# A change to a kernel

A Trainium2 kernel in raw Bass. Each change is traced through the code before it is run; then its result is given, and at the end why.

## The inputs

From the reference program:

~~~python
D_MODEL = 1024
BATCH = 1
SEQ = 1024
DEPTH = 2
GRID_W = 64
CTX_LEN = 256
HEAD_DIM = 64
NA_HEADS = 6
NA_WIN_ROWS = 8
NA_WIN_COLS = 16
GQA_HEADS = 6
GQA_KV_HEADS = 2
Q_BLOCK = 128
ROPE_THETA = 10000.0
HG_HEADS = 4
HG_CHUNK = 64
LB_FLOOR = 1e-30
WA = NA_HEADS * HEAD_DIM
WB = GQA_HEADS * HEAD_DIM
WKV = GQA_KV_HEADS * HEAD_DIM
WC = HG_HEADS * HEAD_DIM
MIX_WIDTH = WA + WB + WC
COL_LAYOUT = (('a_k', WA), ('a_v', WA), ('b_k', WKV), ('b_v', WKV), ('c_f', WC), ('c_b', WC), ('c_i', WC),
              ('a_q', WA), ('b_q', WB), ('c_q', WC), ('c_g', WC))
KEY_SIDE_COLS = 2 * WA + 2 * WKV + 3 * WC
IN_COLS = KEY_SIDE_COLS + WA + WB + 2 * WC
D_FF = 2816
CONV_W = 3
N_MOD = 6
DEEPNORM_ALPHA = (2.0 * DEPTH) ** 0.25
DEEPNORM_BETA = (8.0 * DEPTH) ** -0.25
LN_EPS = 1e-6
RMS_EPS = 1e-6
kernel_name = 'hybrid_natten_gqa_hgrn2_dit_block'
_drawn_inputs = setup_inputs
def setup_inputs(seed: int = 0) -> dict:
    key = jax.random.key(seed)
    ks = jax.random.split(key, 21)
    def nrm(k, shape, scale):
        return jax.random.normal(k, shape, jnp.float32) * scale
    D = D_MODEL
    return {
        'x': nrm(ks[0], (BATCH, SEQ, D), 1.0),
        'c': nrm(ks[1], (BATCH, D), 1.0),
        'ctx': nrm(ks[2], (BATCH, CTX_LEN, D), 1.0),
        'c_ctx': nrm(ks[3], (D,), 1.0),
        'w_ada': nrm(ks[4], (DEPTH, D, N_MOD * D), 0.5 * D ** -0.5),
        'b_ada': nrm(ks[5], (DEPTH, N_MOD * D), 0.02),
        'w_in': nrm(ks[6], (DEPTH, D, IN_COLS), D ** -0.5),
        'w_out': nrm(ks[7], (DEPTH, MIX_WIDTH, D), DEEPNORM_BETA * MIX_WIDTH ** -0.5),
        'na_rpb': nrm(ks[8], (DEPTH, NA_HEADS, 2 * NA_WIN_ROWS - 1, 2 * NA_WIN_COLS - 1), 0.1),
        'q_norm': 1.0 + nrm(ks[9], (DEPTH, HEAD_DIM), 0.02),
        'k_norm': 1.0 + nrm(ks[10], (DEPTH, HEAD_DIM), 0.02),
        'hg_lower_bound': 1.0 + nrm(ks[11], (DEPTH, 2, WC), 0.1),
        'hg_norm': 1.0 + nrm(ks[12], (DEPTH, HEAD_DIM), 0.02),
        'ln1_g': 1.0 + nrm(ks[13], (DEPTH, D), 0.02),
        'ln1_b': nrm(ks[14], (DEPTH, D), 0.02),
        'w_up': nrm(ks[15], (DEPTH, D, 2 * D_FF), D ** -0.5),
        'conv_w': nrm(ks[16], (DEPTH, CONV_W, 2 * D_FF), CONV_W ** -0.5),
        'conv_b': nrm(ks[17], (DEPTH, 2 * D_FF), 0.02),
        'w_down': nrm(ks[18], (DEPTH, D_FF, D), DEEPNORM_BETA * D_FF ** -0.5),
        'ln2_g': 1.0 + nrm(ks[19], (DEPTH, D), 0.02),
        'ln2_b': nrm(ks[20], (DEPTH, D), 0.02),
    }
def setup_inputs(seed=0):
    import zlib
    import numpy as np
    out = dict(_drawn_inputs(seed))
    spreads = {}
    factors = {'ctx': 6.899,
     'c_ctx': 3.063,
     'b_ada': 5.545,
     'na_rpb': 64.0,
     'q_norm': 23.527,
     'k_norm': 21.982,
     'hg_lower_bound': 8.0,
     'hg_norm': 51.434,
     'conv_b': 8.0}
    for name, (base, spread) in spreads.items():
        noise = np.random.default_rng([zlib.crc32(name.encode()), seed]).standard_normal(out[name].shape)
        drawn = base * np.exp(spread * noise) if base else spread * noise
        out[name] = jnp.asarray(drawn.astype(out[name].dtype))
    for name, factor in factors.items():
        out[name] = (out[name] * factor).astype(out[name].dtype)
    return out
~~~

## The kernel

This version passes the check below. Parts that the changes do not touch are left out, as marked.

~~~python
from contextlib import ExitStack
from functools import partial
import concourse.bass as bass
from concourse import mybir
P = 128
D = 1024
KT = D // P
LAT, CTX = 1024, 256
T = LAT + CTX
NT, NTL = T // P, LAT // P
DEPTH = 2
GRID_W, ROWS = 64, LAT // 64
# ... lines 13 to 15 left out
D_FF = 2816
FT = D_FF // P
# ... lines 18 to 28 left out
CHUNK = 64
# ... lines 30 to 32 left out
STRIP_W = 8
NEAR_W = 3 * STRIP_W
def strips(p):
    first, last = max(p - 1, 0), min(p + 1, NTL - 1)
# ... lines 37 to 63 left out
N_EARLY = (8, 0)
# ... lines 65 to 71 left out
    l, which = STAGES[st]
# ... lines 73 to 76 left out
    l, which = STAGES[st]
# ... lines 78 to 87 left out
    for p, (first, many) in enumerate(stat_groups(nq)):
# ... lines 89 to 98 left out
LN_EXP_SET = "natural_log_exp_and_others"
# ... lines 100 to 102 left out
    def on(self, instruction, by=1):
# ... lines 104 to 119 left out
FAST_FROM = {DEPTH - 1: 6}
HALF = LAT // 2
# ... lines 122 to 220 left out
def build(nc, x, c, ctx, c_ctx, w_ada, b_ada, w_in, w_out, na_rpb, q_norm, k_norm, hg_lower_bound, hg_norm,
# ... lines 222 to 229 left out
    with ExitStack() as stack:
# ... lines 231 to 233 left out
        psum = stack.enter_context(nc.psum_tensor("psum", [P, 8, 512], F32))
# ... lines 235 to 242 left out
        H, O, W = 0, 8 * KT * T, 12 * KT * T
        G = W + 6 * KT * P * 4
        C = G + 51200
        h_hi = place("h_hi", [KT, T], H, F32R)
        h_lo = place("h_lo", [KT, T], H + 4 * KT * T, F32R)
# ... lines 248 to 287 left out
        def g(name, shape, at_float, dtype=F32):
            return place(name, shape, G + 4 * at_float, dtype)
# ... lines 290 to 324 left out
        S = mod_rows
# ... lines 326 to 400 left out
        fast_f = FAST_FROM[fast_l]
        N_FAST = FT - fast_f
        half_w = 12 * KT * P
        ring_at = W + half_w * (plan.tile["up", fast_l, fast_f - 1, 0] % 2)
        pair_at = W + half_w * (1 - plan.tile["up", fast_l, fast_f - 1, 0] % 2)
        f_gate = g("f_gate", [LAT], 0)
        up_u = g("up_u", [2, LAT], LAT)
        t_one = g("t_one", [4, HALF], LAT)
        taken = g("taken", [3, HALF], 3 * LAT)
        up_raw = [place("up_raw0", [2, KT * P], pair_at), g("up_raw1", [2, KT * P], 3 * LAT + 3 * HALF)]
        t4_lo = g("t4_lo", [4, HALF], 5 * LAT + 3 * HALF, F32R)
        up_sums = g("up_sums", [2, HALF], 7 * LAT + 3 * HALF)
        t_scratch = g("t_scratch", [HALF], 8 * LAT + 3 * HALF)
        up_ops = [place(f"up_op{n}", [2, HALF], ring_at + 8 * HALF * n if n < 3 else pair_at + 16 * HALF, F32R) for n in range(4)]
        t2_hi, t2_lo, t3_hi, t3_lo, t4_hi = [place(f"t_part{n}", [4, HALF], O + 16 * HALF * n, F32R) for n in range(5)]
# ... lines 416 to 419 left out
            return x.rearrange("p (k n) -> p k n", n=P)
        def in_w(n, at_):
# ... lines 422 to 427 stand in the diff
        f2_raw = [place(f"f2_raw{n}", [HALF], O + 12 * HALF * n) for n in range(N_F2)]
        f2_hi = [place(f"f2_hi{n}", [HALF], O + 12 * HALF * n + 4 * HALF, F32R) for n in range(N_F2)]
        f2_lo = [place(f"f2_lo{n}", [HALF], O + 12 * HALF * n + 8 * HALF, F32R) for n in range(N_F2)]
# ... lines 431 to 469 left out
        def freed(*key):
            if key in plan.third:
                return s["freed_third"], plan.third[key] + 1
            n = plan.use[key]
            return s[f"freed{n % 2}"], n // 2 + 1
# ... lines 475 to 479 left out
        def final(i):
            return psum[:, 2 * (i % 4):2 * (i % 4) + 2, :].rearrange("p b n -> p (b n)")
# ... lines 482 to 487 left out
        Y_BANK, Z_BANK = 3 * gate_slot, 3 * gate_slot + 1
        def x_bank(i):
            return 6 + i % 2
# ... lines 491 to 562 left out
        def _(sp):
# ... lines 564 to 569 left out
            def load_weights(n):
# ... lines 571 to 578 left out
                if kind == "out":
                    cols = w_out[l][:, P * a:P * a + P]
# ... lines 581 to 620 left out
            def load_residual(l, m):
                cols = slice(P * m, P * m + P)
# ... lines 623 to 632 left out
            def feed_forward_loads(l):
# ... lines 634 to 636 left out
                def load_up(i):
                    if i == 1:
                        sp.wait_ge(*full("F", l, fast_f - 1, 1))
                    elif i >= 2:
                        sp.wait_ge(s["op_ready"], 7 * (i - 1))
# ... lines 642 to 645 left out
                def load_down(n):
                    if n == 1:
                        sp.wait_ge(s["op_ready"], 7 * N_FAST)
                    elif 2 <= n < N_W2:
                        sp.wait_ge(s["prod_done"], 7 * N_FAST)
# ... lines 651 to 654 left out
                def load_f(n):
                    group, k = divmod(n, FT)
                    if n < 2:
                        sp.wait_ge(s["prod_done"], 7 * (N_FAST - 1) + 3)
                    elif n < N_F2:
                        sp.wait_ge(s["prod_done"], 7 * N_FAST)
# ... lines 661 to 663 left out
                    sp.dma_start(f2_raw[n % N_F2][:], f_mid[k][:, HALF * group:HALF * group + HALF])\
                      .then_inc(s[f"f2_landed{n % N_F2}"], 16)
                weights_up_to("up", l, 1, 1)
# ... lines 667 to 676 stand in the diff
                    store(fast_f + i - 1)
                    if i + 2 < N_FAST:
                        load_up(i + 2)
                    if i == N_FAST - 2:
# ... lines 681 to 686 left out
                sp.wait_ge(s["r_stored"], 2 * 16 * KT)
# ... lines 688 to 692 left out
                store(FT - 1)
                ln_in.on(sp.dma_start(n_g, spread(ln2_g[l]).rearrange("p (k n) -> p k n", n=P)), 16)
                ln_in.on(sp.dma_start(n_b, spread(ln2_b[l]).rearrange("p (k n) -> p k n", n=P)), 16)
# ... lines 696 to 703 stand in the diff
                    weights_up_to("in", l, COL["a_q"] + P * r)
                    if (l, r) == (0, 0):
# ... lines 706 to 708 left out
                    if r == 0:
                        for qr in range(ROWS):
                            row = ROWS - 1 - qr
                            at_ = 0 if row < ROWS // 2 else GRID_W // 2
# ... lines 713 to 719 left out
                        if l:
                            sp.wait_ge(s["hk_ready"], KT + 4)
                            sp.wait_ge(s["r_stored"], 16 * KT)
# ... lines 723 to 736 left out
                def load_late(j):
                    m, a = late_tiles(l)[j]
                    behind = j if j < N_EARLY[l] else j - 2 if j >= N_EARLY[l] + 3 else 0
                    if behind:
                        sp.wait_ge(s["late_used"], first_late + behind)
# ... lines 742 to 780 left out
        def _(pool):
# ... lines 782 to 790 left out
            def split_up_to(*tile):
                end = plan.tile[tile] + 1
                for n in range(done[0], end):
                    split_tile(n)
                done[0] = end
# ... lines 796 to 805 left out
            def fast_weights():
                one, two = up_sums[:, 0], up_sums[:, 1]
                for i in range(N_FAST):
                    raw = up_raw[(i + 1) % 2]
                    a11, a12, a21, a22 = [raw[:, n // 2, HALF * (n % 2):HALF * (n % 2) + HALF] for n in range(4)]
                    def low(j, whole):
                        n = 7 * i + j
                        pool.wait_ge(s["op_hi"], n + 1)
                        pool.tensor_tensor(up_ops[n % 4][:, 1], whole, up_ops[n % 4][:, 0].bitcast(F32), ALU.subtract)\
                            .then_inc(s["op_ready"], 1)
                    pool.wait_ge(s[f"raw_landed{(i + 1) % 2}"], AGAIN + 32 * (i // 2 + 1))
                    if i:
                        pool.wait_ge(s["op_ready"], 7 * i)
                    pool.tensor_tensor(one, a21, a22, ALU.add).then_inc(s["sum_done"], 1)
# ... lines 820 to 837 stand in the diff
                    pool.wait_ge(s["w2_hi"], n + 1)
                    if n == 1:
                        pool.wait_ge(s["prod_done"], 7 * N_FAST)
                    pool.tensor_tensor(lo, raw, hi.bitcast(F32), ALU.subtract).then_inc(s["w2_ready"], 1)
            for l in range(DEPTH):
                if l:
                    split_up_to("in", l, COL["a_v"])
                    odd_products(2 * l - 1, [("in", l, COL["a_q"])])
                split_up_to("in", l, C_PARTS[0][1])
                pool.wait_ge(s["khi_ready"], l + 1)
                pool.tensor_tensor(k_lo[:], b_k[:], k_hi[l][:].bitcast(F32), ALU.subtract).then_inc(s["klo_ready"], 1)
# ... lines 849 to 855 stand in the diff
                    split_up_to("down", l, NPAIR - 1, 1)
        @block.tensor
        def _(pe):
            def wait(token):
                if token is not None and token[1] > 0:
                    pe.wait_ge(*token)
# ... lines 862 to 1278 left out
            def phase_c(l):
# ... lines 1280 to 1320 left out
                def att(n, tile):
# ... lines 1322 to 1330 left out
                    def product(head, b):
                        rows_ = slice(HD * head, HD * head + HD)
                        for c in range(2):
                            dst = acc[CHUNK * c:CHUNK * c + CHUNK, second * head + CHUNK * b:second * head + CHUNK * b + CHUNK]
                            t = P * b + CHUNK * c
                            if n == 0:
                                for a in (KF, KB):
                                    last = pe.matmul(dst, c_x[rows_, tile, a, t:t + CHUNK], c_x[rows_, tile, QF, t:t + CHUNK],
                                                     start=(a == KF), stop=(a == KB))
                            else:
                                h = STEPS[n - 1]
                                last = pe.matmul(dst, c_ko[rows_, tile, t:t + CHUNK],
                                                 alternate(tile, QB, QF, h, rows_, t, CHUNK), start=True, stop=True)
                        return last
# ... lines 1345 to 1353 left out
                def added(k):
# ... lines 1355 to 1359 left out
                    def product(half, at_):
                        b, c = ((at_ + NTL) % NT, half) if way == 0 else (NT - 1 - at_, 1 - half)
                        rows_ = slice(CHUNK * c, CHUNK * c + CHUNK)
                        for head in range(2):
                            to = slice(HD * head, HD * head + HD)
                            v = slice(P * tile + HD * head, P * tile + HD * head + HD)
                            last = pe.matmul(acc[to, 7 * P * half + CHUNK * at_:7 * P * half + CHUNK * at_ + CHUNK],
                                             c_kd[rows_, k % 2, b, to], c_v[rows_, b, v], start=True, stop=True)
                        return last
                    fill(two_halves(NT, product, True), *key)
                def outputs(tile, amid={}):
# ... lines 1371 to 1376 left out
                    def product(c, b):
                        rows_ = slice(CHUNK * c, CHUNK * c + CHUNK)
                        for head in range(2):
                            v = slice(P * tile + HD * head, P * tile + HD * head + HD)
                            bank = (head, (second * c + CHUNK * b) // 512)
                            last = pe.matmul(at_(head, c, b), c_v[rows_, b, v], c_att[rows_, tile, head, b, :],
                                             start=bank not in begun, stop=False)
                            begun.add(bank)
                            if b == nq - 1:
                                done.append(bank_order.on(last))
                        return last
# ... lines 1388 to 1436 left out
            def phase_o(l, last_mean_squares):
# ... lines 1438 to 1456 left out
                for m in range(KT):
# ... lines 1458 to 1467 left out
                        wait((s["set_taken"], 4 * l + 1))
                        statistics(2 * l, 0)
# ... lines 1470 to 1480 stand in the diff
                                             stop=k == KT // 2 - 1 and pass_ == 2, skip_group_check=not begins)
                    last.then_inc(s["prod_done"], 1)
                def tokens(rows_, half):
                    cols = slice(HALF * half, HALF * half + HALF)
                    return h_hi[:, rows_, cols], h_lo[:, rows_, cols]
                low, high = slice(0, KT // 2), slice(KT // 2, KT)
                wait((s["x1b_taken"], len(pieces(NT)) * 2 * l + 2 * len(pieces(q_tiles(l))) + 2))
                for i in range(N_FAST):
# ... lines 1489 to 1506 stand in the diff
            def down_by_token(l):
                def free_banks(i):
                    if Z_BANK in (2 * i, 2 * i + 1):
                        wait((s["u_done"], 3 * N_FAST))
                    elif Y_BANK in (2 * i, 2 * i + 1):
                        wait((s["u_done"], 3 * (N_FAST - 1) + 1))
                    if i == 3:
                        wait((s["snap_done"], 4 * N_FAST))
                def part(n, i, begins, closes):
                    tokens = slice(P * i, P * i + P)
# ... lines 1517 to 1529 left out
                for group in range(2):
                    for k in range(FT - LAST_STEPS):
# ... lines 1532 to 1534 left out
                        for i in range(4):
                            if k == 0 and group:
                                wait((s["y_freed"], i + 1))
# ... lines 1538 to 1551 left out
            def phase_f(l):
# ... lines 1553 to 1561 left out
                            gemm(("up", l, f, half), ("F", l, f, half), groups(l), between=moments_at if (f, half) == (2, 0) else {})
                    fast_up(l)
                    return down_by_token(l)
                for i in range(NPAIR + 1):
# ... lines 1566 to 1569 left out
                                    gemm(("up", l, f, half), ("F", l, f, half), groups(l),
                                         between=moments_at if (f, half) == (2, 0) else {})
# ... lines 1572 to 1575 left out
                    if i:
                        wait((s["a_ready"], nth("ff", l, 2 * i - 1)))
                        for q in range(2):
                            for m in range(4 * q, 4 * q + 4):
# ... lines 1580 to 1586 left out
                                def down(parts, **more):
                                    return gemm(("down", l, i - 1, q), ("Y", l, i - 1, m), parts, kt=2, col=P * (m % 4),
                                                x_hi=f_hi[:, (i - 1) % 2], x_lo=f_lo[:, (i - 1) % 2], **more)
# ... lines 1590 to 1609 left out
        def _(dve):
            own = Signal(s["dve_step"])
            def step(ins):
                token = own.on(ins)
                dve.wait_ge(*token)
                return token
            def also(ins):
                return own.on(ins)
# ... lines 1618 to 1620 left out
            def say(name, ins):
                ins.then_inc(s[name], 1)
# ... lines 1623 to 1637 left out
            def take_modulation_rows(first, many=1):
                cols = slice(P * first, P * (first + many))
# ... lines 1640 to 1663 left out
            def normed(dst, src, key):
                mean, r = mean_of(key)
# ... lines 1666 to 1861 left out
                def tt(out_, a, b, op):
                    step(dve.tensor_tensor(out_, a, b, op))
# ... lines 1864 to 2162 left out
            def phase_o(l):
# ... lines 2164 to 2177 left out
                if l:
                    residual_gains(2 * l - 1)
                    for n in range(2):
                        dve.wait_ge(*freed("old", l, n))
# ... lines 2182 to 2209 left out
                for k in range(5, KT):
                    last = raw_low(2 * l, k)
# ... lines 2212 to 2230 stand in the diff
                raw = w2[n % N_W2][0]
                dve.wait_ge(s[f"w2_landed{n % N_W2}"], AGAIN + 16 * (n // N_W2 + 1))
                if n == 0:
                    dve.wait_ge(s["gates_spread"], 2)
                say("w2_gated", dve.tensor_tensor(raw, raw, gate_row, ALU.mult))
            def low_tokens(n):
                dve.wait_ge(s["f2_hi"], n + 1)
# ... lines 2238 to 2249 stand in the diff
                    last_norm(i)
                for k in range(2):
                    dve.wait_ge(s[f"x1_stored{k}"], 16 * NTL // 2)
                return s["x1_ready"], NTL
            def phase_f(l):
# ... lines 2255 to 2257 left out
                def residual(k):
                    w = P * q_tiles(l)
                    x = y_chan[:, k, 0:w]
                    dve.wait_ge(s["x1b_taken"], moments_spread)
                    step(dve.tensor_tensor(x, x, x1_b[0][:, 0:w], ALU.mult))
                    say("xn_ready", dve.tensor_tensor(x, x, x1_b[1][:, 0:w], ALU.subtract))
                def conv(f, half):
# ... lines 2265 to 2268 left out
                    dve.wait_ge(s["conv_start"], nth("conv", l, f, half))
                    parts = [(0, LAT)] + [(LAT, T)] * ctx_too
                    for j in (0, 2):
                        at_col = 224 * l + MODS + 2 * FT * j + FT * half + f
                        for a, b in parts:
# ... lines 2274 to 2276 left out
                            if (j, b) == (2, parts[-1][1]) and fast:
                                say("tapped", ins)
                                dve.wait_ge(s["tapped"], 2 * (f - fast_f) + half + 1)
# ... lines 2280 to 2285 left out
                def scaled(half):
                    acc = slot("F", l, 0, half)[:, 0:w]
                    dve.wait_ge(*full("F", l, 0, half))
# ... lines 2289 to 2293 left out
                def low_half(f):
                    dve.wait_ge(s["a_hi_ready"], nth("ff", l, f))
                    hi, lo = f_hi[:, f // 2 % 2, f % 2, 0:w], f_lo[:, f // 2 % 2, f % 2, 0:w]
                    say("a_ready", dve.tensor_tensor(lo, f_t[:, 0, 0:w], hi.bitcast(F32), ALU.subtract))
                def add_up(i, m):
                    key = ("Y", l, i, m)
                    dve.wait_ge(*full(*key))
                    if i:
                        dve.wait_ge(*freed("Y", l, i - 1, m))
                        if m == 1 and shared(l, i - 1):
                            dve.wait_ge(*freed("Y", l, i - 1, 0))
                    else:
                        dve.wait_ge(s["res_ready"], KT * 2 * l + m + 1)
                    return gated_residual(key, m, l, 5, y_chan[:, m])
# ... lines 2308 to 2382 stand in the diff
                        if i:
                            conv(f - 1, 1)
# ... lines 2385 to 2398 stand in the diff
                normed_tiles(2 * l, {0: [partial(scaled, 0)], 1: [partial(conv, 0, 0)], 3: [partial(scaled, 1)],
                                     4: [partial(conv, 0, 1)]})
# ... lines 2401 to 2469 left out
        def _(act):
            own = Signal(s["act_step"])
            def step(ins):
                token = own.on(ins)
                act.wait_ge(*token)
                return token
# ... lines 2476 to 2478 left out
            def say(name, ins):
                ins.then_inc(s[name], 1)
            def copy(dst, src, scale=1.0):
                return act.activation(dst, src, ACT.Copy, scale=scale)
# ... lines 2483 to 2502 left out
            def rstd_of(key):
                n = nth("stat", *key)
                w, i = (n - 1) // NT % 2, (n - 1) % NT
                act.wait_ge(s["mean_ready"], n)
                r = rstd[:, w, i:i + 1]
                step(act.activation(r, mv[:, w, i, 1:2], ACT.Ln, bias=EPS))
                say("rstd_ready", act.activation(r, r, ACT.Exp, scale=-0.5))
# ... lines 2510 to 2702 left out
            def phase_c(l):
# ... lines 2704 to 2751 left out
                for tile in range(2):
# ... lines 2753 to 2755 left out
                    for part in range(4):
                        rows_ = slice(32 * part, 32 * part + 32)
                        cols = slice(32 - 32 * (part % 2), 64 - 32 * (part % 2))
# ... lines 2759 to 2823 left out
            def phase_o(l):
# ... lines 2825 to 2827 left out
                def residual_piece(m, n):
                    t0, tn, _ = pieces(nq)[n]
                    act.wait_ge(s["xt_full"], 3 * m + n + 1)
                    if n == 0 and m >= 2:
                        act.wait_ge(*freed("W", l, m - 2))
                    say("xt_taken", copy(o_res[:, m % 2, t0:t0 + tn], psum[:, 6, 0:tn], ALPHA))
                def residual(m):
                    if l == 0:
                        for n in range(len(pieces(nq))):
                            residual_piece(m, n)
                        return
                    x = o_x[:, m % 2, 0:NTL].rearrange("p i d -> p (i d)")
                    act.wait_ge(s["xn_ready"], KT + m + 1)
                    say("res_ready", act.activation(x, x, ACT.Identity, scale=res_gain[:, 0, m:m + 1],
                                                    bias=res_gain[:, 1, m:m + 1]))
# ... lines 2843 to 2847 left out
                for n, raw in enumerate(((0, 1), (2, 3), (4, 5, 6))):
                    if l == 0:
                        residual_piece(m, n)
                    elif n == 0:
                        residual(m)
# ... lines 2853 to 2857 left out
                raw_high(2 * l, m, ("W", l, m))
                return s["z_hi"], KT * (2 * l + 1)
# ... lines 2860 to 2875 stand in the diff
                    rstd_of(("y", i))
                return s["rstd_ready"], nth("stat", "y", NTL - 1)
            def phase_f(l):
                w = T if q_tiles(l) == NT else LAT
                def take_moments():
                    many = len(pieces(q_tiles(l)))
                    done = len(pieces(NT)) * 2 * l
                    for n in range(2):
                        for j, (t0, tn, _) in enumerate(pieces(q_tiles(l))):
# ... lines 2885 to 2894 left out
                def residual(k):
                    act.wait_ge(s["xn_ready"], KT * 2 * l + k + 1)
                    say("res_ready", act.activation(y_chan[:, k, 0:w], y_chan[:, k, 0:w], ACT.Identity,
                                                    scale=res_gain[:, 0, k:k + 1], bias=res_gain[:, 1, k:k + 1]))
                def begin(f, half):
# ... lines 2900 to 2903 left out
                    elif fast:
                        act.wait_ge(s["u_done"], 3 * (f - fast_f) + (3, 2)[half])
                        if half:
                            act.wait_ge(s["snap_done"], 4 * (f - fast_f) + 4)
# ... lines 2908 to 2919 left out
                def silu(f):
                    if l in FAST_FROM and f >= fast_f:
                        act.wait_ge(s["tapped"], 2 * (f - fast_f) + 1)
                    else:
                        act.wait_ge(*freed("F", l, f, 0))
                    gate_ = gate_of(l, f)[:, 0:w]
                    say("silu_done", act.activation(gate_, gate_, ACT.Silu))
# ... lines 2927 to 2931 left out
                def high_differences(k):
                    for n, (whole, t_hi) in enumerate(((taken[:, 1], t3_hi), (taken[:, 0], t2_hi), (taken[:, 2], t4_hi))):
                        act.wait_ge(s["t_whole"], 3 * k + n + 1)
                        say("t_split_hi", copy(t_hi[:, k], whole))
                def last_high_differences():
                    act.wait_ge(*full("F", l, fast_f - 1, 1))
                    for k in range(4):
                        say("t_split_hi", copy(h_hi[:, k, HALF:LAT], t_one[:, k]))
                def high_operand(n):
                    i, j = divmod(n, 7)
                    raw = up_raw[(i + 1) % 2]
                    if n < 4:
# ... lines 2944 to 3027 stand in the diff
                    return two_phases()
                high_half(0)
                for half in range(2):
                    begin(1, half)
                silu(1)
# ... lines 3033 to 3081 left out
    axis, half, freq = lane % HD // 32, lane % 32 // 16, lane % 16
# ... lines 3083 to 3086 left out
        first = min(max(w - WIN_C // 2, 0), GRID_W - WIN_C)
# ... lines 3088 to 3104 left out
~~~

## The check

Each version is built for the chip and then run in the instruction-level simulator with its race detector on. The run must end, and the outputs must be finite and agree with the reference within bounds. A version can fail by a data race, a semaphore race, a deadlock, NaN or inf, wrong values, a read of memory that it has not written, or a refusal by the build. The simulator fills memory that was never written with NaN and refuses most reads of bytes that still belong to an earlier tile. The race detector takes semaphore waits and drains, with what follows from them, as order. Queue order serves between TensorE's matmuls and transposes, except in the row-tile case below; on another engine it does not order a compute instruction's write after an earlier compute instruction's read, whatever the distance. It also counts as data races, when nothing orders them, two engines on one PSUM bank and 32-partition quadrant, reads included; two matmuls from different row tiles of one tiling mode into one bank and quadrant; and two Pool instructions in which different Q7 cores both read or both write the same 16 partitions, the cores being counted from each operand's start partition. A wait on an engine's compute instruction covers its earlier compute instructions. Most reads of SBUF or PSUM bytes last written under another tensor's name are refused, padding included.

## Change 1, to the kernel above

~~~diff
--- before.py
+++ after.py
@@ -422,6 +422,7 @@
             raw = place(f"w2_raw{n}", [KT, P], at_)
             hi, lo = [place(f"w2_{x}{n}", [KT, P], at_ + 4 * KT * P * (1 + y), F32R) for y, x in enumerate(("hi", "lo"))]
             return raw[:], hi[:], lo[:]
+        y_copy = g("y_copy", [4, D], 3 * LAT)
         w2 = [(h_raw[:, :, LAT + P:T], h_lo[:, :, LAT:LAT + P], h_lo[:, :, LAT + P:T]), in_w(1, pair_at), in_w(2, ring_at)]
         w2 += [tuple(tiles_of(x[:, 3 * n + j, 0:LAT]) for j, x in enumerate((l_raw, h_lo, h_lo))) for n in range(2)]
         n_g, n_b = [tiles_of(l_raw[:, k, 0:LAT]) for k in (6, 7)]
@@ -667,10 +668,11 @@
                 for f in range(fast_f - 1):
                     weights_up_to("up", l, min(f + 2, fast_f - 1), 1)
                     store(f)
-                    if f == 2:
+                    if f == 1:
                         for k in range(KT):
                             sp.wait_ge(s["res_ready"], KT * 2 * l + k + 1)
                             sp.dma_start(r_mid[k], y_chan[:, k, 0:LAT]).then_inc(s["r_stored"], 16)
+                    if f == 2:
                         load_up(0)
                 load_up(1)
                 for i in range(N_FAST):
@@ -696,8 +698,8 @@
                 for n in range(5, 2 * FT):
                     load_down(n)
                     load_f(n)
-                    if n == FT + 3:
-                        for i in range(4):
+                    for i, behind in enumerate((4, 5, 7, 9)):
+                        if n == FT + behind:
                             store_out(i)
             for l in range(DEPTH):
                 for r in range(3):
@@ -820,18 +822,28 @@
                     low(0, a11)
                     pool.wait_ge(s["sum_done"], 4 * i + 1)
                     pool.tensor_tensor(two, one, a11, ALU.subtract).then_inc(s["sum_done"], 1)
-                    low(1, one)
+                    low(1, a12)
                     pool.wait_ge(s["sum_done"], 4 * i + 2)
-                    pool.wait_ge(s["op_ready"], 7 * i + 2)
-                    pool.tensor_tensor(one, a11, a21, ALU.subtract).then_inc(s["sum_done"], 1)
                     low(2, two)
                     pool.wait_ge(s["op_ready"], 7 * i + 3)
                     pool.tensor_tensor(two, a12, two, ALU.subtract).then_inc(s["sum_done"], 1)
-                    low(3, a12)
+                    if i == 0:
+                        for k in range(4):
+                            pool.wait_ge(s["t_split_hi"], 13 + k)
+                            pool.tensor_tensor(h_lo[:, k, HALF:LAT], t_one[:, k], h_hi[:, k, HALF:LAT].bitcast(F32), ALU.subtract)\
+                                .then_inc(s["t_ready"], 1)
+                    low(3, one)
+                    pool.wait_ge(s["op_ready"], 7 * i + 4)
+                    pool.tensor_tensor(one, a11, a21, ALU.subtract).then_inc(s["sum_done"], 1)
                     pool.wait_ge(s["sum_done"], 4 * i + 4)
                     low(4, one)
                     low(5, two)
                     low(6, a22)
+            def low_differences(k):
+                for n, (whole, t_hi, t_lo) in enumerate(((taken[:, 1], t3_hi, t3_lo), (taken[:, 0], t2_hi, t2_lo),
+                                                         (taken[:, 2], t4_hi, t4_lo))):
+                    pool.wait_ge(s["t_split_hi"], 3 * k + n + 1)
+                    pool.tensor_tensor(t_lo[:, k], whole, t_hi[:, k].bitcast(F32), ALU.subtract).then_inc(s["t_ready"], 1)
             def down_low_halves():
                 for n in range(2 * FT):
                     raw, hi, lo = w2[n % N_W2]
@@ -849,7 +861,9 @@
                 split_up_to("up", l, 0, 1)
                 odd_products(2 * l, [("up", l, 1, half) for half in range(2)])
                 if l in FAST_FROM:
-                    split_up_to("up", l, fast_f - 1, 1)
+                    for k in range(4):
+                        split_up_to("up", l, fast_f - 2 + k // 2, k % 2)
+                        low_differences(k)
                     fast_weights()
                     down_low_halves()
                 else:
@@ -1470,11 +1484,13 @@
                     if m >= 2:
                         statistics(2 * l, m - 1)
             def fast_up(l):
-                def product(i, j, bank, x_hi, x_lo, begins=True):
+                def product(i, j, bank, x_hi, x_lo, begins=True, made=None):
                     n = 7 * i + j
                     hi, lo = up_ops[n % 4][:, 0], up_ops[n % 4][:, 1]
                     wait((s["op_ready"], n + 1))
                     for k in range(KT // 2):
+                        if made:
+                            wait((s["t_ready"], made + k + 1))
                         for pass_, (w, a) in enumerate(((hi, x_hi), (hi, x_lo), (lo, x_hi))):
                             last = pe.matmul(psum[:, bank, :], w[:, P * k:P * k + P], a[:, k],
                                              start=begins and k == 0 and pass_ == 0,
@@ -1489,18 +1505,18 @@
                     if i >= 2:
                         wait((s["snap_done"], 4 * (i - 2) + 4))
                     product(i, 0, x_bank(i), *tokens(low, 0))
+                    wait((s["u_done"], 3 * (i - 1) + 1) if i else freed("F", l, fast_f - 1, 0))
+                    product(i, 1, Y_BANK, *tokens(high, 0))
+                    wait((s["snap_done"], 4 * i + 1))
+                    if i == 0:
+                        wait((s["t_ready"], 12))
+                    product(i, 2, x_bank(i), t2_hi, t2_lo, begins=False)
                     if i:
                         wait((s["u_done"], 3 * (i - 1) + 3))
-                    else:
-                        wait(freed("F", l, fast_f - 1, 0))
-                        wait((s["t_ready"], 16))
-                    product(i, 1, Z_BANK, *tokens(low, 1))
-                    wait((s["snap_done"], 4 * i + 1))
-                    product(i, 2, x_bank(i), t2_hi, t2_lo, begins=False)
-                    wait((s["u_done"], 3 * (i - 1) + 1) if i else None)
-                    product(i, 3, Y_BANK, *tokens(high, 0))
+                    product(i, 3, Z_BANK, *tokens(low, 1), made=None if i else 12)
+                    wait((s["snap_done"], 4 * i + 2))
+                    product(i, 4, x_bank(i), t3_hi, t3_lo, begins=False)
                     wait((s["snap_done"], 4 * i + 3))
-                    product(i, 4, x_bank(i), t3_hi, t3_lo, begins=False)
                     product(i, 5, Z_BANK, *tokens(high, 1), begins=False)
                     wait((s["u_done"], 3 * i + 2))
                     product(i, 6, x_bank(i), t4_hi, t4_lo, begins=False)
@@ -2212,19 +2228,21 @@
                 return last
             def last_norm(i):
                 key = ("y", i)
-                y = final(i)
+                y = y_copy[:, i] if i < 4 else final(i)
                 if i == 0:
                     dve.wait_ge(s["ln_landed"], 32)
-                dve.wait_ge(s["y_full"], i + 1)
+                if i < 4:
+                    dve.wait_ge(s["y_freed"], i + 1)
+                else:
+                    dve.wait_ge(s["y_full"], i + 1)
                 moments(y, key)
                 mean, r = mean_of(key)
                 x = n_x1[:, i % 2].rearrange("p (k n) -> p k n", n=P)
                 if i > 1:
                     dve.wait_ge(s[f"x1_stored{i % 2}"], 16 * (i // 2))
                 dve.wait_ge(s["mean_ready"], nth("stat", *key))
-                say("y_freed", dve.scalar_tensor_tensor(out=x, in0=y.rearrange("p (k n) -> p k n", n=P), scalar=mean,
-                                                        in1=n_g, op0=ALU.subtract, op1=ALU.mult))
-                dve.wait_ge(s["y_freed"], i + 1)
+                step(dve.scalar_tensor_tensor(out=x, in0=y.rearrange("p (k n) -> p k n", n=P), scalar=mean, in1=n_g,
+                                              op0=ALU.subtract, op1=ALU.mult))
                 dve.wait_ge(s["rstd_ready"], nth("stat", *key))
                 say("x1_ready", dve.scalar_tensor_tensor(out=x, in0=x, scalar=r, in1=n_b, op0=ALU.mult, op1=ALU.add))
             def gate_weights(n):
@@ -2238,12 +2256,12 @@
                 say("f2_ready", dve.tensor_tensor(f2_lo[n % N_F2][:], f2_raw[n % N_F2][:], f2_hi[n % N_F2][:].bitcast(F32),
                                                   ALU.subtract))
             def phase_post():
-                for n in range(2, 2 * FT):
+                for n in range(3, 2 * FT):
                     if n == FT + 3:
-                        for i in range(3):
+                        for i in range(2):
                             last_norm(i)
-                    if n == FT + 4:
-                        last_norm(3)
+                    if n in (FT + 5, FT + 6):
+                        last_norm(n - FT - 3)
                     gate_weights(n)
                     low_tokens(n)
                 for i in range(4, NTL):
@@ -2308,75 +2326,57 @@
                 def differences(k):
                     first, then = slice(0, HALF), slice(HALF, LAT)
                     up, down = KT // 2 + k, k
-                    hi, lo = h_hi[:].bitcast(F32), h_lo[:].bitcast(F32)
                     one, two, three, four = t_one[:, k], taken[:, 0], taken[:, 1], taken[:, 2]
-                    def tt(out_, a, b, op, whole=False):
-                        ins = dve.tensor_tensor(out_, a, b, op)
-                        if whole:
-                            say("t_whole", ins)
-                        else:
-                            step(ins)
-                    also(dve.tensor_tensor(t_scratch[:], lo[:, down, then], lo[:, down, first], ALU.subtract))
-                    tt(one, hi[:, down, then], hi[:, down, first], ALU.subtract)
-                    tt(one, one, t_scratch[:], ALU.add)
-                    also(dve.tensor_tensor(t_scratch[:], lo[:, up, then], lo[:, down, then], ALU.subtract))
-                    tt(three, hi[:, up, then], hi[:, down, then], ALU.subtract)
-                    tt(three, three, t_scratch[:], ALU.add, whole=True)
-                    tt(two, hi[:, up, then], one, ALU.subtract)
-                    tt(two, two, lo[:, up, then], ALU.add, whole=True)
+                    def whole(out_, row, cols):
+                        return dve.tensor_tensor(out_, h_hi[:, row, cols].bitcast(F32), h_lo[:, row, cols].bitcast(F32), ALU.add)
+                    if k:
+                        dve.wait_ge(s["t_ready"], 3 * k)
+                    also(whole(three, down, then))
+                    also(whole(t_scratch[:], down, first))
+                    also(whole(two, up, then))
+                    step(whole(four, up, first))
+                    step(dve.tensor_tensor(one, three, t_scratch[:], ALU.subtract))
+                    say("t_whole", dve.tensor_tensor(three, two, three, ALU.subtract))
+                    dve.wait_ge(s["t_whole"], 3 * k + 1)
+                    say("t_whole", dve.tensor_tensor(two, two, one, ALU.subtract))
                     dve.wait_ge(s["t_whole"], 3 * k + 2)
-                    tt(four, hi[:, up, first], two, ALU.subtract)
-                    tt(four, four, lo[:, up, first], ALU.add, whole=True)
-                    for n, (whole, t_hi, t_lo) in enumerate(((three, t3_hi, t3_lo), (two, t2_hi, t2_lo), (four, t4_hi, t4_lo))):
-                        dve.wait_ge(s["t_split_hi"], 3 * k + n + 1)
-                        dve.wait_ge(s["t_whole"], 3 * k + n + 1)
-                        say("t_ready", dve.tensor_tensor(t_lo[:, k], whole, t_hi[:, k].bitcast(F32), ALU.subtract))
-                    dve.wait_ge(s["t_ready"], 3 * k + 3)
-                def last_differences():
-                    for k in range(4):
-                        dve.wait_ge(s["t_split_hi"], 13 + k)
-                        say("t_ready", dve.tensor_tensor(h_lo[:, k, HALF:LAT], t_one[:, k], h_hi[:, k, HALF:LAT].bitcast(F32),
-                                                         ALU.subtract))
-                    dve.wait_ge(s["t_ready"], 16)
+                    say("t_whole", dve.tensor_tensor(four, four, two, ALU.subtract))
                 def joined(i, n):
                     if n == 0:
-                        dve.wait_ge(s["prod_done"], 7 * i + 4)
+                        dve.wait_ge(s["prod_done"], 7 * i + 2)
                         ins = dve.tensor_tensor(up_u[:, 0, 0:HALF], psum[:, Y_BANK, :], taken[:, 0], ALU.add)
                     elif n == 1:
                         dve.wait_ge(s["prod_done"], 7 * i + 5)
-                        ins = dve.tensor_tensor(up_u[:, 1, HALF:LAT], psum[:, x_bank(i), :], taken[:, 1], ALU.add)
+                        ins = dve.tensor_tensor(up_u[:, 1, HALF:LAT], psum[:, x_bank(i), :], taken[:, 2], ALU.add)
                     else:
                         dve.wait_ge(s["prod_done"], 7 * i + 6)
-                        ins = dve.tensor_tensor(up_u[:, 0, HALF:LAT], psum[:, Z_BANK, :], taken[:, 2], ALU.add)
+                        ins = dve.tensor_tensor(up_u[:, 0, HALF:LAT], psum[:, Z_BANK, :], taken[:, 1], ALU.add)
                     say("u_done", ins)
                 def two_phases():
                     gated(0)
                     for half in range(2):
                         conv(1, half)
                     gated(1)
+                    for k in range(4):
+                        residual(k)
                     conv(2, 0)
-                    for k in range(3):
+                    for k in range(4, 8):
                         residual(k)
                     conv(2, 1)
                     gated(2)
-                    for k in range(3, 6):
-                        residual(k)
+                    dve.wait_ge(s["r_stored"], 2 * 16 * KT)
+                    differences(0)
                     conv(3, 0)
-                    for k in range(6, 8):
-                        residual(k)
                     conv(3, 1)
                     gated(3)
-                    dve.wait_ge(s["r_stored"], 2 * 16 * KT)
-                    differences(0)
+                    differences(1)
                     conv(4, 0)
-                    differences(1)
+                    differences(2)
                     conv(4, 1)
                     gated(4)
-                    differences(2)
-                    conv(5, 0)
                     differences(3)
-                    last_differences()
-                    conv(5, 1)
+                    for half in range(2):
+                        conv(5, half)
                     gated(5)
                     for i in range(N_FAST):
                         f = fast_f + i
@@ -2385,14 +2385,20 @@
                             gated(f - 1)
                         if i == N_FAST - 1:
                             gate_weights(0)
+                        if i == 0:
+                            dve.wait_ge(s["t_ready"], 16)
                         for n in range(3):
-                            dve.wait_ge(s["snap_done"], 4 * i + (1, 2, 3)[n])
+                            dve.wait_ge(s["snap_done"], 4 * i + (1, 3, 3)[n])
                             joined(i, n)
+                            if n == 1 and i == N_FAST - 1:
+                                low_tokens(0)
+                                low_tokens(1)
+                        if i == N_FAST - 1:
+                            gate_weights(1)
                         conv(f, 0)
-                    low_tokens(0)
-                    low_tokens(1)
-                    gate_weights(1)
                     conv(FT - 1, 1)
+                    gate_weights(2)
+                    low_tokens(2)
                     gated(FT - 1)
                     return s["a_whole"], nth("ff", l, FT - 1)
                 norm_tail(2 * l)
@@ -2860,16 +2866,22 @@
             def high_weights(n):
                 act.wait_ge(s["w2_gated"], n + 1)
                 say("w2_hi", copy(w2[n % N_W2][1], w2[n % N_W2][0]))
+            def out_of_banks(i):
+                act.wait_ge(s["y_full"], i + 1)
+                say("y_freed", copy(y_copy[:, i], final(i)))
             def high_tokens(n):
                 act.wait_ge(s[f"f2_landed{n % N_F2}"], AGAIN + 16 * (n // N_F2 + 1))
                 say("f2_hi", copy(f2_hi[n % N_F2][:], f2_raw[n % N_F2][:]))
             def phase_post():
                 for n in range(2, 2 * FT):
                     if n == FT + 3:
-                        for i in range(3):
+                        for i in range(2):
+                            out_of_banks(i)
+                        for i in range(2):
                             rstd_of(("y", i))
-                    if n == FT + 4:
-                        rstd_of(("y", 3))
+                            out_of_banks(i + 2)
+                    if n in (FT + 5, FT + 6):
+                        rstd_of(("y", n - FT - 3))
                     high_tokens(n)
                     high_weights(n)
                 for i in range(4, NTL):
@@ -2944,84 +2956,88 @@
                         act.wait_ge(*full("F", l, fast_f - 1, n // 3))
                     else:
                         act.wait_ge(s["prod_done"], n - 3)
-                    if j in (0, 3, 6):
+                    if j in (0, 1, 6):
                         act.wait_ge(s[f"raw_landed{(i + 1) % 2}"], AGAIN + 32 * (i // 2 + 1))
                         src = raw[:, j // 6, HALF * (j > 0):HALF * (j > 0) + HALF]
                     else:
-                        of_sum = {1: 0, 2: 1, 4: 2, 5: 3}[j]
-                        act.wait_ge(s["sum_done"], 4 * i + of_sum + 1)
-                        src = up_sums[:, of_sum % 2]
+                        act.wait_ge(s["sum_done"], 4 * i + {3: 1, 2: 2, 5: 3, 4: 4}[j])
+                        src = up_sums[:, 0 if j in (3, 4) else 1]
                     say("op_hi", copy(up_ops[n % 4][:, 0], src))
                 def take(i, n):
-                    act.wait_ge(s["prod_done"], 7 * i + (1, 2, 3, 7)[n])
+                    act.wait_ge(s["prod_done"], 7 * i + (1, 3, 4, 7)[n])
                     if n == 3:
                         if i:
                             act.wait_ge(s["tapped"], 2 * i)
                         say("snap_done", copy(up_u[:, 1, 0:HALF], psum[:, x_bank(i), :]))
                         return
                     if i:
-                        act.wait_ge(s["u_done"], 3 * (i - 1) + (1, 2, 3)[n])
+                        act.wait_ge(s["u_done"], 3 * (i - 1) + (1, 3, 2)[n])
                     else:
                         act.wait_ge(s["t_ready"], 12)
-                    say("snap_done", copy(taken[:, n], psum[:, Z_BANK if n == 1 else x_bank(i), :]))
+                    say("snap_done", copy(taken[:, n], psum[:, Z_BANK if n == 2 else x_bank(i), :]))
                 def two_phases():
                     for half in range(2):
                         begin(1, half)
                     silu(1)
                     take_moments()
-                    begin(2, 0)
-                    silu(2)
                     for k in range(3):
                         residual(k)
+                    begin(2, 0)
+                    residual(3)
+                    silu(2)
+                    for k in range(4, 6):
+                        residual(k)
                     begin(2, 1)
-                    for k in range(3, 6):
+                    for k in range(6, 8):
                         residual(k)
+                    high_differences(0)
                     begin(3, 0)
                     silu(3)
-                    for k in range(6, 8):
-                        residual(k)
                     begin(3, 1)
-                    high_differences(0)
+                    high_differences(1)
                     begin(4, 0)
                     silu(4)
-                    high_differences(1)
+                    high_differences(2)
                     begin(4, 1)
-                    high_differences(2)
-                    begin(5, 0)
-                    silu(5)
                     high_differences(3)
                     for n in range(3):
+                        if n == 2:
+                            begin(5, 0)
                         high_operand(n)
+                    silu(5)
                     last_high_differences()
+                    high_operand(3)
                     begin(5, 1)
                     for i in range(N_FAST):
                         f = fast_f + i
                         def ahead(j):
                             if 7 * i + j + 3 < 7 * N_FAST:
                                 high_operand(7 * i + j + 3)
-                        ahead(0)
                         if i:
+                            ahead(0)
                             take(i - 1, 3)
-                            begin(f - 1, 1)
                         take(i, 0)
                         ahead(1)
+                        if i:
+                            begin(f - 1, 1)
+                            silu(f - 1)
+                        ahead(2)
                         take(i, 1)
-                        ahead(2)
+                        ahead(3)
                         take(i, 2)
-                        ahead(3)
                         ahead(4)
                         ahead(5)
                         if i == N_FAST - 1:
                             high_weights(0)
+                            for n in range(2):
+                                high_tokens(n)
+                        ahead(6)
                         begin(f, 0)
-                        ahead(6)
-                        silu(f)
-                    act.preload_act_table_set(LN_EXP_SET)
-                    high_tokens(0)
-                    high_tokens(1)
+                    high_weights(1)
                     take(N_FAST - 1, 3)
                     begin(FT - 1, 1)
-                    high_weights(1)
+                    silu(FT - 1)
+                    act.preload_act_table_set(LN_EXP_SET)
                     return phase_post()
                 norm_tail(2 * l, {0: [partial(begin, 0, 0)], 2: [partial(silu, 0)], 3: [partial(begin, 0, 1)]})
                 if l in FAST_FROM:
~~~

### Trace

1. Hunks in order.
- `y_copy = g("y_copy", [4, D], 3 * LAT)`: new SBUF name over G floats 3072 to 7168.
- SP: `r_mid` stores move to f == 1; `load_up(0)` stays at f == 2; `store_out(i)` goes to n = FT+4, 5, 7, 9.
- Pool: operand order becomes a11, a12, two, one; Pool takes over the `t_lo` and `h_lo` subtractions, interleaved with splits.
- PE: Y product becomes j=1 and Z product j=3; waits renumbered; `made` waits on `t_ready`.
- DVE: `last_norm` reads `y_copy` for i < 4; `phase_post` starts at 3; `differences`, `joined` and `two_phases` are rewritten.
- ACT: `out_of_banks`; `take`, `high_operand` and the silu order change.

2. Does `y_copy` hit live bytes? It covers `taken` (3072–4608), `up_raw1` (4608–6656) and part of `t4_lo` (6656–8704). ACT writes it after `act.wait_ge(s["y_full"], i + 1)`. PE reaches that after product 6 of the last trip (the t4 reader) and after `free_banks` has waited `u_done` 3*N_FAST, so `joined` has read `taken`. Pool's and ACT's reads of `up_raw1` precede `op_ready`, which PE waited for. Each row is written whole before `dve.wait_ge(s["y_freed"], i + 1)`, so no foreign-name read arises. The placements of `n_x1` and the reloaded residual are left out, so overlap there cannot be checked. The operands are PSUM to SBUF on ScalarE, which is legal.

3. `y_freed` count: four ACT increments instead of eight DVE ones. The printed waiters are PE, `wait((s["y_freed"], i + 1))` for i 0..3, and DVE, `dve.wait_ge(s["y_freed"], i + 1)` for i < 4. ACT at n = FT+3 issues copies 0, 1, then rstd 0, copy 2, rstd 1, copy 3. rstd 0 needs the mean from `last_norm(0)`, which needs only copy 0. No cycle. The dropped `y_freed` wait after the subtraction is replaced by `step`, which still orders the in-place final multiply.

4. `store_out` placement. `last_norm(2)` stands before DVE n = FT+5 and waits `x1_stored0` ≥ 16, from SP's n = FT+4. With five w2 slots load FT+4 needs product FT−1, already fed. `last_norm(3)` before n = FT+6 waits for store 1 at FT+5, whose load needs product FT; that needs `y_freed` 1..4, all given by ACT at FT+3. `last_norm(4)` needs stores 0 and 2; FT+9 = 31 < 44. It ends.

5. `gate_weights(2)` and `low_tokens(2)` now precede `gated(FT - 1)`. Could SP be in `store(FT - 1)` before loading 2? The later loop starts at `range(5, 2 * FT)`, and between `store(FT - 1)` and it stand only the two ln loads. So loads 0..4 are in the lines before the store. Their waits are `prod_done` 7*N_FAST, reachable. `f2_hi` 3 comes from ACT's `phase_post` n=2, after silu(FT−1), which needs only `tapped` 2*15+1 from `conv(FT-1,0)`, already issued on DVE.

6. `low_tokens(0)`, `(1)` between `joined(15,1)` and `(15,2)`. ACT's `high_tokens` needs `load_f`, gated by `prod_done` 7*15+3. f2 slots 0 and 1 occupy O bytes 0–12288, inside t2_hi and t2_lo (0–16384). Product j=2 is still the t2 one, so +3 covers it. PE product 6 waits `u_done` 3i+2, given before these tokens, so even a load behind 7*N_FAST can proceed. The r reload lines are left out.

7. Algebra of weights. Pool: one=a21+a22, two=one−a11, then two=a12−two after `op_ready` 7i+3, then one=a11−a21 after 7i+4. Those waits follow `op_hi` of the same n, so ACT's reads are over. ACT's map {3:1, 2:2, 5:3, 4:4} with row 0 for 3 and 4 agrees; raw j=1 gives `raw[:,0,HALF:]`, a12; j=6 gives a22.

8. PE banks, trip i. j0 x; j1 Y after `u_done` 3(i−1)+1; j2 x after snap 4i+1; j3 Z after `u_done` 3(i−1)+3; j4 x after snap 4i+2; j5 Z after snap 4i+3; j6 x after `u_done` 3i+2. ACT takes: n=1 at prod 3 reads x, n=2 at prod 4 reads Z. `joined` 1 adds x to `taken[:, 2]` (Z product), `joined` 2 adds Z to `taken[:, 1]` (sum of j0 and j2). These equal the old sums with names swapped. `take` waits (1, 3, 2) match the readers of rows 0, 1, 2. Every reader of a bank is waited before PE re-enters it.

9. `differences(k)`. one=three−scratch (down then − down first); three=up then − down then; two=up then − one; four=up first − two: the same values as before. `step(whole(four…))` covers the three preceding `also`. `three` is overwritten after the `step` that read it; `two` after `t_whole` 3k+1; `four` after 3k+2. Next k rewrites `taken` after `t_ready` 3k, which follows Pool's and hence ACT's reads. `t_scratch` is protected by the `step`.

10. Pool cycle check. Before `low_differences(0)` comes split (4,0), whose slot needs PE's F(3,0); DVE waits for its result only in `differences(1)`, after both conv(3). `differences(2)` needs `t_ready` 6, split (4,1), PE F(3,1), consumed. `differences(3)` needs 9, split (5,0), after F(4,0), consumed; SP loads tile 5 at f=3 before `store(3)`. ACT's `high_differences(2)` precedes begin(4,1), and DVE's `differences(2)` precedes conv(4,1). No loop appears.

11. First trip. ACT: operands 0, 1, begin(5,0), operand 2 (`sum_done` 2, before Pool's low 1), silu(5), last high differences, operand 3. Pool's four `t_split_hi` 13..16 waits come after low(2), already fed. `t_ready` reaches 16; j3's `made=12` waits 13..16. `h_hi`/`h_lo` columns HALF:LAT of rows 0..3 are rewritten after full F(5,1) and `t_whole` 12, so PE and DVE reads are over; products 0 and 1 read other columns. `up_u` lies over `t_one`; DVE waits `t_ready` 16 before `joined`.

12. Middle trip, ACT i: ahead(0) needs prod 7i, take(i−1,3), take(i,0), ahead(1) needs `sum_done` 4i+4, fed by op 7i+3. begin(f−1,1) then feeds conv(f−1,1); silu(f−1) needs tapped 2(i−1)+1, given in DVE's previous trip. begin(f,0) waits `u_done` 3i+3, after `gated(f-1)` on DVE. The last trip feeds `high_weights(1)` from `gate_weights(1)` after `joined(15,2)`; its load needs `op_ready` 112, from ahead(3).

13. Early part: SP at f == 1 waits for all `res_ready`. ACT and DVE reach residual 7 through begin(2,1) and conv(2,1), needing weights loaded at f=0. DVE's `r_stored` wait follows gated(2). `load_up(0)` still stands after `store(2)`, so every residual read is over.

14. Weighing: no printed line gives a fault. The riskiest new access is ACT's `y_copy` write over `taken` and `up_raw1`, closed by `act.wait_ge(s["y_full"], i + 1)`; what remains is unseen placement of neighbouring buffers. The forecast is a pass.

Verdict before the run: it passes the check (chance of passing: 83 in 100).

### Result

The version passed the check. It also gave the right result on a Trainium2 chip.

## Why change 1 passed

A near version failed with a data race:

~~~text
RaceCondition: Single-core race (core 0)
WRITE(up_u_170) without proper synchronization with prior op READ(t_one_171) which is Pool instruction #322, but this WRITE is only synchronized with Pool instructions through #319.
Prior Instruction I-2062 :  PL TensorTensor wait:S[t_split_hi]>=13 out=[dt.float32r@h_lo_50_set+512:[[10240, 128], [1, 512]]] in=[dt.float32@t_one_171_set:[[2048, 128], [1, 512]], dt.float32@h_hi_49_set+512:[[10240, 128], [1, 512]]] op=AluOpType.subtract  update:S[t_ready]++1
[cut]
~~~

From that version to this one:

~~~diff
--- before.py
+++ after.py
@@ -423,5 +423,5 @@
             hi, lo = [place(f"w2_{x}{n}", [KT, P], at_ + 4 * KT * P * (1 + y), F32R) for y, x in enumerate(("hi", "lo"))]
             return raw[:], hi[:], lo[:]
-        y_copy = g("y_copy", [4, D], 3 * LAT + 3 * HALF)
+        y_copy = g("y_copy", [4, D], 3 * LAT)
         w2 = [(h_raw[:, :, LAT + P:T], h_lo[:, :, LAT:LAT + P], h_lo[:, :, LAT + P:T]), in_w(1, pair_at), in_w(2, ring_at)]
         w2 += [tuple(tiles_of(x[:, 3 * n + j, 0:LAT]) for j, x in enumerate((l_raw, h_lo, h_lo))) for n in range(2)]
@@ -2386,4 +2386,6 @@
                         if i == N_FAST - 1:
                             gate_weights(0)
+                        if i == 0:
+                            dve.wait_ge(s["t_ready"], 16)
                         for n in range(3):
                             dve.wait_ge(s["snap_done"], 4 * i + (1, 3, 3)[n])
~~~

The tightest place is the first fast trip. Both `up_u` and `t_one` are placed at `LAT`, so `up_u[:, 0, 0:HALF]`, written by `joined(0, 0)`, is the same memory as `t_one[:, 0]`. The change moves the four `h_lo` subtractions that read `t_one` from DVE to Pool. The removed `last_differences` ended with a DVE wait on `t_ready` 16; this version replaces it with `if i == 0: dve.wait_ge(s["t_ready"], 16)` before `joined`.

The near version lacks those two lines. It also places `y_copy` at `3 * LAT + 3 * HALF`, which the message does not involve. Its message names a write to `up_u` against Pool's read of `t_one` in I-2062, Pool instruction #322, the k = 0 subtraction waiting `t_split_hi` >= 13. The write was ordered only through #319. `joined(0, 0)` waits `prod_done` 2, whose product waits `op_ready` 2, which covers `low(1)`. `low(2)` and the next subtraction follow before k = 0, so #319 is likely `low(1)`; the message does not name the writer's id, so `joined(0, 0)` is likely too.

`snap_done` 1 does not help: `take(0, 0)` waits `prod_done` 1 and `t_ready` 12, and neither covers the four subtractions. The 16th increment comes from the last `t_one` read, so the wait covers all four. The rule is the checker's, stated in the message: a write must be ordered after another engine's earlier read.

The trace in hindsight. Step 11 decided it: "DVE waits `t_ready` 16 before `joined`".

Step 5 is false in "Their waits are `prod_done` 7*N_FAST": `load_down(1)` waits `op_ready` 7*N_FAST = 112, and only n = 2 to 4 wait `prod_done` 112. Step 13 is false in "ACT and DVE reach residual 7 through begin(2,1) and conv(2,1)": DVE issues `residual(7)` before `conv(2, 1)`. Neither changes the verdict.

Step 5's place of loads 0 to 4 is inferred from left-out lines; steps 2 and 6 left unseen placements and reloads open. The pass settles these doubts for the simulator, and the chip run gave the right result.

To carry over. When work that reads a buffer moves to another engine and the old engine then overwrites an alias of that buffer, check that the overwriting engine still waits for the last moved read, and count what its other waits really cover.
